# A change to a kernel

A Trainium2 kernel in raw Bass. Each change is traced through the code before it is run; then its result is given, and at the end why.

## The inputs

From the reference program:

~~~python
D_MODEL = 2048
BATCH = 1
SEQ = 256
DEPTH = 1
DEC_BATCH = 8
DEC_SEQ = 4
PAST_LEN = 2048
PAGE_SIZE = 128
ATT_HEADS = 8
KV_HEADS = 2
HEAD_DIM = 128
GROUP = ATT_HEADS // KV_HEADS
ROT_DIM = HEAD_DIM // 4
ROPE_THETA = 500000.0
IDX_HEADS = 16
IDX_DIM = 64
IDX_ROT_DIM = IDX_DIM // 4
IDX_SCALE = (IDX_HEADS ** -0.5) * (IDX_DIM ** -0.5)
TOPK_MAX = 256
Q_BLOCK = 128
SSM_WIDTH = 512
SSM_GROUP = 16
SSM_GROUPS = SSM_WIDTH // SSM_GROUP
SSM_STATE = 64
D_FF = 5504
CONV_W = 3
PLE_DIM = 256
EPS = 1e-6
ATT_Q_W = ATT_HEADS * HEAD_DIM
ATT_KV_W = KV_HEADS * HEAD_DIM
IDX_Q_W = IDX_HEADS * IDX_DIM
IN_SIZES = (ATT_Q_W, ATT_KV_W, ATT_KV_W, IDX_Q_W, IDX_DIM, IDX_HEADS, SSM_WIDTH, D_MODEL, D_MODEL)
IN_SPLITS = tuple(int(s) for s in np.cumsum(IN_SIZES)[:-1])
IN_WIDTH = int(sum(IN_SIZES))
kernel_name = "dsa_s5_gated_hybrid_step"
F32 = jnp.float32
~~~

The reference program's inputs, by name, type and shape:

~~~text
x_prompt: float32 [1, 256, 2048]
x_sample: float32 [8, 4, 2048]
cache_k: float32 [1, 160, 128, 2, 128]
cache_v: float32 [1, 160, 128, 2, 128]
cache_idx_k: float32 [1, 160, 128, 64]
state_ssm_re: float32 [1, 8, 32, 64]
state_ssm_im: float32 [1, 8, 32, 64]
state_conv: float32 [1, 8, 2, 11008]
page_table: int32 [8, 16]
p_prompt: float32 [1, 1, 256, 256]
p_sample: float32 [1, 8, 4, 256]
g_mix: float32 [1, 2048]
w_in: float32 [1, 2048, 7248]
g_q: float32 [1, 128]
g_k: float32 [1, 128]
ssm_a_re: float32 [1, 32, 64]
ssm_a_im: float32 [1, 32, 64]
ssm_log_dt: float32 [1, 32]
ssm_b_re: float32 [1, 32, 64, 16]
ssm_b_im: float32 [1, 32, 64, 16]
ssm_c_re: float32 [1, 32, 16, 64]
ssm_c_im: float32 [1, 32, 16, 64]
ssm_d: float32 [1, 512]
w_glu: float32 [1, 512, 512]
w_att_br: float32 [1, 1024, 2048]
w_ssm_br: float32 [1, 512, 2048]
w_o: float32 [1, 2048, 2048]
g_ffn: float32 [1, 2048]
w_up: float32 [1, 2048, 11008]
conv_w: float32 [1, 3, 11008]
conv_b: float32 [1, 11008]
w_down: float32 [1, 5504, 2048]
w_ple: float32 [1, 256, 2048]
g_ple: float32 [1, 2048]
g_pg: float32 [1, 2048]
w_pg: float32 [1, 2048, 2048]
~~~

## The kernel

This version passes the check below. Parts that the changes do not touch are left out, as marked.

~~~python
from contextlib import ExitStack
import numpy as np
import concourse.bass as bass
from concourse import mybir
from concourse.alu_op_type import AluOpType as ALU
ACT = mybir.ActivationFunctionType
F32 = mybir.dt.float32
F32R = mybir.dt.float32r
BF16 = mybir.dt.bfloat16
I32 = mybir.dt.int32
AX = mybir.AxisListType.X
P = 128
D = 2048
TP = 256
NB, TQ = 8, 4
TS = NB * TQ
NT = TP + TS
PAST = 2048
PAGE = 128
NPAGE = PAST // PAGE
KD = D // P
HEADS, KVH, HD = 8, 2, 128
GRP = HEADS // KVH
IH, IDIM = 16, 64
TOPK_P = min(256, TP // 4)
TOPK_S = min(256, (PAST + TQ) // 4)
G_SSM, C_SSM, N_SSM = 32, 16, 64
W_SSM = G_SSM * C_SSM
T16 = int(TP ** 0.5)
SPAIR = G_SSM // 2
FF = 5504
FT = FF // P
FG = 8
PLE = 256
EPS = 1e-6
SLOT = PAST // P
MASKED = -1.0e38
TAKEN = -3.0e38
OFF = -1.0e30
MAGIC = 12582912.0
C_Q, C_K, C_V, C_IQ, C_IK, C_U, C_GA = 0, 1024, 1280, 1536, 2560, 2640, 3152
EXT_S = 2 + TP
EXT = EXT_S + NB * (TQ + 2)
CONVN = EXT - 2
R_MIX, R_FFN, R_PG, R_PLE, R_DT, R_ARE, R_AIM, R_GQ, R_GK, R_D = 0, 16, 32, 48, 64, 80, 96, 112, 113, 114
R_ALL = R_D + W_SSM // P
TURN = 2 * np.pi
TURN_HI = 6.28125
TURN_LO = float(TURN - 6.28125)
UP_STEPS = 2 + 2 + 4 + 3 + 3
COARSE = 6144.0
HALF = 0.4999999
def constants():
    f = np.float32
    pos = np.concatenate([np.arange(TP), np.tile(PAST + np.arange(TQ), NB)]).astype(f)
    def rope(width, rot, heads):
# ... lines 57 to 67 left out
        return [np.tile(x, (heads, 1)).astype(f) for x in (cos, sin)] + [big.astype(f)]
# ... lines 69 to 78 left out
    cs = np.zeros((TS, TQ), f)
    off = np.zeros((TS, NB, TQ), f)
# ... lines 81 to 97 left out
                row = j2 * 64 + h * TQ + q
                hs[64 + h, row] = 1
                for b in range(NB):
                    wm[row, b, j2, b * TQ + q] = (IH ** -0.5) * (IDIM ** -0.5)
    c["c_heads"] = hs
    c["c_wmask"] = wm.reshape(P, 2 * NB, TS)
    times = np.tile(np.concatenate([np.arange(T16) * T16, np.arange(T16) + 1]), (P, 1))
    c["c_cols"] = np.concatenate([(np.arange(P) % 8)[:, None], np.full((P, 1), EPS), times], 1).astype(f)
    return c
class Steps:
    def __init__(self, eng, sem):
        self.eng, self.sem, self.n, self.off = eng, sem, 0, None
    def mark(self, ins):
        ins.then_inc(self.sem, 1)
        self.n += 1
        return self.n
    def wait(self):
        self.eng.wait_ge(self.sem, self.n if self.off is None else self.off + self.n)
    def link(self, ins):
        self.mark(ins)
        self.wait()
    def begin(self, i, per):
        self.base, self.per = self.n, per
        self.off = i * per
    def end(self, times):
        assert self.n - self.base == self.per, (self.n - self.base, self.per)
        self.off = None
        self.n = self.base + self.per * times
class Stream:
    SLOTS = 4
    def __init__(self):
        self.c, self.off = 0, None
        self.whole = 0
    def split(self, j=0):
        return self.count(j) - self.whole
    def slot(self, j=0):
        return (self.c + j) % self.SLOTS
    def landed(self, j=0):
        v = 16 * ((self.c + j) // self.SLOTS + 1)
        return v if self.off is None else self.off * (16 // self.SLOTS) + v
    def count(self, j=0):
        v = self.c + j + 1
        return v if self.off is None else self.off + v
    def begin(self, i, per):
        assert per % self.SLOTS == 0
        self.base, self.per, self.off = self.c, per, i * per
    def end(self, times):
        assert self.c - self.base == self.per
        self.off = None
        self.c = self.base + self.per * times
UNITS = {}
# ... lines 149 to 155 left out
U_ALL = _n
def bank(m):
    return 4 + m % 4
class Turns:
    def __init__(self):
        self.k = 0
    def next(self):
        self.k += 1
        return self.k - 1
class Pairs:
    def __init__(self):
        self.s, self.n, self.off = 0, [0, 0], None
    def before(self):
        v = self.n[self.s]
        return v if self.off is None else self.off + v
    def step(self):
        self.n[self.s] += 1
        self.s ^= 1
    def begin(self, i, per):
        self.base, self.per, self.off, self.s0 = list(self.n), per, i * per, self.s
    def end(self, times):
        assert self.s == self.s0 and all(x - y == self.per for x, y in zip(self.n, self.base))
        self.off, self.n = None, [x + self.per * times for x in self.base]
def build(nc, a, o):
    ctx = ExitStack()
    with ctx:
        def sb(name, shape, dt=F32):
            return ctx.enter_context(nc.sbuf_tensor(name, shape, dt))
        def sem(name):
            return ctx.enter_context(nc.semaphore(name))
        def both(name, n):
            with nc.sbuf_tensor(name, [P, n], F32) as plain:
                pass
            return plain, sb(name + "_r", [P, n], F32R)
        def area(x, lo, shape):
            n = int(np.prod(shape))
            names = "abcd"[:len(shape)]
            return x[:, lo:lo + n].rearrange(f"p ({' '.join(names)}) -> p {' '.join(names)}",
                                             **dict(zip(names, shape)))
# ... lines 195 to 219 left out
        x_saved = nc.dram_tensor("x_saved", (P, KD * NT), F32).ap()
        oT = sb("oT", [P, HEADS, NT])
# ... lines 222 to 231 left out
        cols = sb("cols", [P, R_ALL])
        convT = sb("convT", [P, 2 * FT, 20])
        tok = sb("tok", [P, 3, 512 + 80])
        sc = sb("sc", [P, 80])
        rstd = sb("rstd", [P, 2, NT])
        pidx = sb("pidx", [P, NB], I32)
        pidf = sb("pidf", [P, NB])
        pscore = sb("pscore", [P, 2, 2, TP])
        selb = sb("selb", [TS, PAST + TS], BF16)
        ident, turn_q, turn_i, ones = (mats[:, k, :] for k in range(4))
        ropes = area(fg, 0, (4, NT))
        cout = tok[:].rearrange("p a b -> p (a b)")[:, 0:36 * FT].rearrange("p (s f r) -> p s f r", s=2, f=FT)
        ps = ctx.enter_context(nc.psum_tensor("ps", [P, 8, 512], F32))
        landed = [sem(f"weights_landed{s}") for s in range(Stream.SLOTS)]
        used = sem("weights_used")
        out = [sem(f"products_out{s}") for s in range(2)]
        filled = sem("unit_filled")
        freed = [sem(f"unit_freed{s}") for s in range(4)]
        first_in = sem("first_constants_in")
        sined = sem("rotary_sine_part_ready")
        small_ready, trig_ready = sem("small_ready"), sem("trig_ready")
        consts_in, x_in, conv_in, small_in = sem("consts_in"), sem("x_in"), sem("conv_in"), sem("small_in")
        table_in, table_ready = sem("table_in"), sem("table_ready")
        idx_in = [sem(f"idx_keys_in{s}") for s in range(2)]
        x_ready = sem("x_transposed")
        squares, squares_used = sem("squares_ready"), sem("squares_used")
        rstd_ready = sem("root_ready")
        normed = sem("normed")
        a_out = sem("projections_out")
        head_normed, roped, tok_ready = sem("head_normed"), sem("roped"), sem("tok_ready")
        wb_ready = sem("indexer_weights_ready")
        relu_ready, relu_summed, relu_weighed = sem("relu_ready"), sem("relu_summed"), sem("relu_weighed")
        blk_scored, blk_out = sem("block_scored"), sem("block_out")
        pb_ready = sem("prompt_mask_ready")
        sb_ready = sem("sample_mask_ready")
        ssm_in, ssm_tabs = sem("ssm_in"), sem("ssm_tables_ready")
        trig_in, trig_out = sem("angles_ready"), sem("sines_ready")
        state_ready, state_used = sem("states_ready"), sem("states_used")
        y_ready, z_ready, glu_ready = sem("y_ready"), sem("z_ready"), sem("glu_ready")
        ssm_done, state_out = sem("ssm_done"), sem("state_rows_ready")
        p_max, p_exp, p_norm, p_turned = sem("p_max"), sem("p_exp"), sem("p_norm"), sem("p_turned")
        k_in, v_in = [sem(f"k_in{s}") for s in range(2)], [sem(f"v_in{s}") for s in range(2)]
        k_turned, s_scored, s_exp = sem("k_turned"), sem("s_scored"), sem("s_exp")
# ... lines 275 to 282 left out
        vec, sca = sem("vector_steps"), sem("scalar_steps")
# ... lines 284 to 295 left out
        def fill_wait(pe, m):
            if m >= 4:
                pe.wait_ge(freed[m % 4], m // 4)
        def col(r):
            return cols[:, r:r + 1]
        def rows(tt):
            return P if tt < 2 else TS
# ... lines 303 to 320 left out
        bus = area(fx, 2752, (2, NB, SPAIR, TQ))
# ... lines 322 to 331 left out
        trig = [area(fh, 1024 + k * 512, (2, TP)) for k in range(2)]
# ... lines 333 to 335 left out
        turned = area(fw, 0, (2, TP))
# ... lines 337 to 340 left out
        psc = [fw[:, 2560 + k * 256:2816 + k * 256] for k in range(2)]
# ... lines 342 to 366 left out
        C_GLU = 2 + 4 + 8 + 12 + 32
        w_in = a["w_in"][0]
        KC = KD // 2
        def load(sp, st, src, n):
            k = src.shape[0] // P
            if st.off is not None or st.c >= st.SLOTS:
                sp.wait_ge(used, st.count() - st.SLOTS)
            sp.dma_start(ring[:, st.slot(), 0:k * n].rearrange("p (k n) -> p k n", n=n),
                         src.rearrange("(k p) n -> p k n", p=P)).then_inc(landed[st.slot()], 16)
            st.c += 1
        def load_pair(sp, st, w, c0, width=256):
            for kc in range(2):
                load(sp, st, w[kc * KC * P:(kc + 1) * KC * P, bass.ds(c0, width)], width)
        def products(pe, st, pr, rhs, widths, chunks=2, kt=KC, norm=None):
            if pr.off is not None or pr.n[pr.s] > 0:
                pe.wait_ge(out[pr.s], pr.before())
            for kc in range(chunks):
                chunk(pe, st, [(2 * pr.s + n, width) for n, width in enumerate(widths)], rhs, kc * kt, kt,
                      kc == 0, kc == chunks - 1, norm)
            pr.step()
# ... lines 387 to 389 left out
            def tile(x, k, n, width):
                c = k * total + n * P
                return x[:, c:c + width]
# ... lines 393 to 408 left out
        def split_high(act, st, n=2048):
            act.wait_ge(landed[st.slot()], st.landed())
            if st.off is not None or st.c >= 2:
                act.wait_ge(used, st.count() - 2)
            nc.scalar.copy(highs[:, st.c % 2, 0:n], ring[:, st.slot(), 0:n]).then_inc(hi_ready, 1)
            st.c += 1
        def split_low(pool, st, n=2048):
            pool.wait_ge(hi_ready, st.split())
            nc.gpsimd.tensor_tensor(lows[:, st.slot(), 0:n], ring[:, st.slot(), 0:n], highs[:, st.c % 2, 0:n].bitcast(F32),
                                    ALU.subtract).then_inc(lo_ready, 1)
            st.c += 1
        def taken(eng, st, pr, chunks=2):
            s = pr.s
            eng.wait_ge(used, st.count(chunks - 1))
            st.c += chunks
            pr.step()
            return ps[:, 2 * s:2 * s + 2, 0:NT], out[s]
        def walk(st, pr, name):
            pairs, chunks = {"ikw": (1, 2), "u": (2, 2), "iq": (4, 2), "qkv": (6, 2), "gates": (16, 2),
                             "glu": (2, 1), "w_o": (8, 2)}[name]
            for _ in range(pairs):
                st.c += chunks
                pr.step()
        def conv_rows_out(eng, copy, n):
            m = UNITS["cout"] + n
            w = min(512, 2 * FF - n * 512)
            eng.wait_ge(filled, m + 1)
            if n >= 12:
                eng.wait_ge(c_stored[n // 2 % 6], 32 * (n // 2 // 6))
            copy(crow[n // 2 % 6][0:18, n % 2 * 512:n % 2 * 512 + w], ps[0:18, bank(m), 0:w]).then_inc(freed[m % 4], 1)
            eng.wait_ge(freed[m % 4], m // 4 + 1)
            eng.sem_inc(c_turned[n % 2], 1)
        block = ctx.enter_context(nc.Block())
        def ffn(eng, st, pr, up, down, more=()):
            counted = ((st, 48),) + (((pr, 16),) if pr else ()) + tuple(more)
            for j in range(FG):
# ... lines 445 to 527 left out
            def load_up(t):
                for half in range(2):
                    load(sp, st, a["w_up"][0][:, bass.ds(t * P + half * FF, P)], P)
            def load_down(t, k):
                for n in range(8):
                    load(sp, st, a["w_down"][0][bass.ds(t * P, k * P), n * 256:(n + 1) * 256], 256)
# ... lines 534 to 556 left out
        def _(pool):
            st, pl_, G = Stream(), Steps(pool, pool_steps), nc.gpsimd
            for b in range(NB):
                pool.dma_start(pidx[:, b:b + 1], a["page_table"][b].unsqueeze(1).unsqueeze(1).to_broadcast([NPAGE, 8, 1])).then_inc(table_in, 16)
            pool.wait_ge(table_ready, 1)
            rows16 = a["cache_idx_k"][0].rearrange("n (r j) d -> (n r) (j d)", j=SLOT)
            pool.wait_ge(filled, UNITS["conv"] + 4)
            def gather_idx(b):
                nc.gpsimd.indirect_dma_start(fw[:, b % 4 * 1024:(b % 4 + 1) * 1024], None, rows16,
                                             bass.IndirectOffsetOnAxis(ap=pidx[:, b:b + 1], axis=0)
                                             ).then_inc(idx_in[b // 4], 16)
# ... lines 568 to 593 left out
            def lows(n):
                for _ in range(n):
                    split_low(pool, st)
# ... lines 597 to 638 left out
            def gather_k(b):
                if b >= 2:
                    pool.wait_ge(k_used, b - 1)
                G.indirect_dma_start((fk, fh)[b % 2][:, 0:4096], None, rows_k,
                                     bass.IndirectOffsetOnAxis(ap=pidx[:, b:b + 1], axis=0)).then_inc(k_in[b % 2], 16)
            def gather_v(b):
                if b >= 2:
                    pool.wait_ge(pv_done, b - 1)
                if b % 4 == 1:
                    pool.wait_ge(s_scored, b // 4 + 1)
                G.indirect_dma_start(fr[:, b % 2 * 4096:(b % 2 + 1) * 4096], None, rows_v,
                                     bass.IndirectOffsetOnAxis(ap=pidx[:, b:b + 1], axis=0)).then_inc(v_in[b % 2], 16)
# ... lines 651 to 677 left out
        def _(act):
            st, pr, ahead = Stream(), Pairs(), Stream()
            sq = fo.rearrange("p (s n) -> p s n", s=2)
            def square_x(base, quarters=range(4)):
                for q in quarters:
                    if q >= 2:
                        act.wait_ge(squares_used, base + q - 1)
                    nc.scalar.activation(sq[:, q % 2, :], xT[:, 4 * q:4 * q + 4, :].rearrange("p k t -> p (k t)"),
                                         ACT.Square).then_inc(squares, 1)
            def root(m, x, width):
                act.wait_ge(filled, m + 1)
                nc.scalar.activation(x, ps[:, bank(m), 0:NT], ACT.Sqrt, bias=eps, scale=1.0 / width).then_inc(freed[m % 4], 1)
                act.wait_ge(freed[m % 4], m // 4 + 1)
                act.sem_inc(rstd_ready, 1)
            act.wait_ge(first_in, 32)
            def h_highs(nth, groups=range(4)):
                for q in groups:
                    act.wait_ge(h_tmp, nth * 4 + q + 1)
                    nc.scalar.copy(rh[:, q * 4 * NT:(q + 1) * 4 * NT], norm_tmp[:, q % 2, :]).then_inc(h_high, 1)
            act.wait_ge(x_ready, 12)
            square_x(0)
# ... lines 699 to 712 left out
            for j in range(12):
                if j < 10:
                    if j >= 4:
                        act.wait_ge(squares_used, 4 + j - 3)
                    nc.scalar.activation(oT[:, j % 4, :], qkvT[:, j, :], ACT.Square).then_inc(squares, 1)
                if j >= 2:
                    if j >= 6:
                        act.wait_ge(head_normed, j - 5)
                    root(UNITS["qkn"] + j - 2, oT[:, 4 + (j - 2) % 4, :], HD)
            def idx_keys(unit, b0):
                for n in range(8):
                    m = UNITS[unit] + n
                    act.wait_ge(filled, m + 1)
                    nc.scalar.copy(idxT[:, b0 + n // 2, n % 2 * 512:(n % 2 + 1) * 512], ps[:, bank(m), :]).then_inc(freed[m % 4], 1)
            idx_keys("idx", 0)
            act.wait_ge(squares_used, 14)
            for n in range(16 + 24):
# ... lines 730 to 736 left out
                elif n >= 20:
                    act.wait_ge(relu_weighed, n - 19)
                nc.scalar.activation(relu[:, n % 4, 0:w], ps[:, bank(m), 0:w], ACT.Relu).then_inc(freed[m % 4], 1)
                act.wait_ge(freed[m % 4], m // 4 + 1)
                act.sem_inc(relu_ready, 1)
            act.wait_ge(relu_weighed, 24)
# ... lines 743 to 747 left out
            def gate_pairs(i, last):
                for n in range(2):
                    if not (last and n):
                        for _ in range(2):
                            split_high(act, ahead)
                    src, free = taken(act, st, pr)
                    nc.scalar.activation(gates[:, bass.ds(i * 4 + 2 * n, 2), :], src, ACT.Sigmoid).then_inc(free, 1)
            with act.Fori(0, 7) as i:
                for x, per in ((ahead, 4), (st, 4), (pr, 1)):
                    x.begin(i, per)
                gate_pairs(i, False)
            for x in (ahead, st, pr):
                x.end(7)
            gate_pairs(7, True)
            assert ahead.c == st.c
            ahead.c += 2
            act.wait_ge(trig_in, 1)
            for k, (half, sign) in enumerate(((0, -1), (1, 1), (0, 1))):
                nc.scalar.activation(tables[:, k], angle[:, half], ACT.Sin, scale=sign * TURN).then_inc(trig_out, 1)
            U = UNITS["step"]
            scale = HD ** -0.5
            for i in range(16):
                act.wait_ge(p_max, i + 1)
                w = P * (i % 2 + 1)
                nc.scalar.activation(psc[i % 2][:, 0:w], psc[i % 2][:, 0:w], ACT.Exp, bias=sc[:, 2 + i % 2:3 + i % 2], scale=scale,
                                     accum_out=sc[:, 4 + i % 2:5 + i % 2]).then_inc(p_exp, 1)
                m = U + 6 * i + 3
                act.wait_ge(filled, m + 1)
                if i >= 2:
                    act.wait_ge(filled, U + 6 * (i - 2) + 5)
                nc.scalar.copy(ppt[i % 2][:, 0:w // P, :], ps[:, bank(m), 0:w].rearrange("p (k t) -> p k t", t=P)).then_inc(freed[m % 4], 1)
                act.wait_ge(freed[m % 4], m // 4 + 1)
                act.sem_inc(p_turned, 1)
            for q in range(4):
                act.wait_ge(y_ready, q + 1)
                nc.scalar.activation(uT[:, q, :], yt[:, q, :], ACT.Gelu_apprx_tanh).then_inc(z_ready, 1)
            for n in range(2):
                src, free = taken(act, st, pr, 1)
                nc.scalar.activation(sg[:, 2 * n:2 * n + 2, :], src, ACT.Sigmoid).then_inc(free, 1)
            act.wait_ge(glu_ready, 1)
            nc.scalar.copy(z_hi, uT).then_inc(z_high, 1)
            act.dma_start(fx[:, 0:8 * NT], x_saved[:, 0:8 * NT]).then_inc(x_back[0], 16)
            kk = Turns()
            def turn(dst, src):
                k = kk.next()
                if k % 2 == 0:
                    act.wait_ge(k_filled, k + 1)
                    nc.scalar.copy(dst, src(k % 2)).then_inc(k_freed[0], 1)
            for half in range(2):
                for b in range(4 * half, 4 * half + 4):
                    if b == 4:
                        act.wait_ge(pv_done, 4)
# ... lines 800 to 804 left out
                nc.scalar.activation(sp_[:, 0:PAST], ps[:, 4:8, :].rearrange("p k n -> p (k n)"), ACT.Exp, bias=sc[:, 11:12],
                                     scale=scale, accum_out=sc[:, 12:13]).then_inc(s_exp, 1)
                nc.scalar.activation(sp_[:, PAST:PAST + TS], ps[:, 3, 0:TS], ACT.Exp, bias=sc[:, 11:12],
                                     scale=scale, accum_out=sc[:, 13:14]).then_inc(s_exp, 1)
                for n in range(4):
                    turn(spT[:, 4 * n:4 * n + 4, :], lambda s: ps[:, s, :].rearrange("p (j n) -> p j n", j=4))
# ... lines 811 to 825 left out
            act.wait_ge(o_ready, 2)
            nc.scalar.copy(rh[:, 0:HEADS * NT], fo).then_inc(o_high, 1)
            for n in (2048, 1024):
                split_high(act, ahead, n)
            for n in range(8):
                for w in (2048, 1024) if n < 7 else (2048, 2048):
                    split_high(act, ahead, w)
                act.wait_ge(m_sum, n + 1)
                nc.scalar.copy(m_hi[:, 2 * n:2 * n + 2, :], gates[:, 2 * n:2 * n + 2, :]).then_inc(m_high, 1)
            act.wait_ge(merged, 8)
            act.dma_start(fx[:, 8 * NT:], x_saved[:, 8 * NT:]).then_inc(x_back[1], 16)
# ... lines 837 to 847 left out
            def up(t, g, j):
# ... lines 849 to 864 left out
                act.wait_ge(a_sum, t + 1)
                nc.scalar.copy(acts_hi[:, g, j, :], act_tmp[:, e, :]).then_inc(a_high, 1)
            def skip_down(t, g, k):
                last, small = k < FG, (FT - 5 * FG) * 256
                before_last = ahead.off is None and not last
                for n in range(8):
                    if not (last and n >= 6):
                        split_high(act, ahead, small if last or (before_last and n >= 6) else 2048)
                    st.c += 1
                    pr.step()
# ... lines 875 to 889 left out
            for q in range(4):
                h_highs(2, (q,))
                for n in (2 * q, 2 * q + 1):
                    s = pr.s
                    act.wait_ge(ple_filled, n + 1)
                    nc.scalar.copy(pl[:, 2 * n:2 * n + 2, :], ps[:, 2 * s:2 * s + 2, 0:NT]).then_inc(out[s], 1)
                    pr.step()
            for s in range(2):
# ... lines 898 to 907 left out
            def pg_pairs(i, last):
                for n in range(2):
                    if not (last and n):
                        for _ in range(2):
                            split_high(act, ahead)
                    src, free = taken(act, st, pr)
                    act.wait_ge(ple_ready, i * 2 + (1 + n))
                    nc.scalar.activation(sig[:, n, :, :], src, ACT.Sigmoid).then_inc(free, 1)
                    act.wait_ge(free, pr.n[pr.s ^ 1] + (0 if pr.off is None else i))
                    act.sem_inc(sig_ready, 1)
            with act.Fori(0, 3) as i:
# ... lines 919 to 925 left out
        def _(ve):
            st, pr = Stream(), Pairs()
            v = Steps(ve, vec)
            V = nc.vector
            def evac(m, dst, src):
                ve.wait_ge(filled, m + 1)
                V.tensor_copy(dst, src).then_inc(freed[m % 4], 1)
            def norm_x(nth, row, turn, low):
                ve.wait_ge(rstd_ready, nth)
                v.link(V.reciprocal(rstd[:, 0, :], rstd[:, 0, :]))
                for q in range(5):
# ... lines 937 to 943 left out
                    if q:
                        w = slice((q - 1) * 4 * NT, q * 4 * NT)
                        ve.wait_ge(h_high, 4 * turn + q)
                        V.tensor_tensor(low[:, w], norm_tmp[:, (q - 1) % 2, :], rh[:, w].bitcast(F32), ALU.subtract).then_inc(normed, 1)
            ve.wait_ge(small_in, 160)
            V.tensor_copy(small[R_DT:R_DT + SPAIR, :].rearrange("j (g n) -> j g n", g=2),
                          dt_raw.unsqueeze(2).to_broadcast([SPAIR, 2, N_SSM])).then_inc(small_ready, 1)
            m = UNITS["small"]
            evac(m, cols[:], ps[:, bank(m), 0:R_ALL])
            for n in range(12):
# ... lines 954 to 956 left out
                V.tensor_copy(xT[:, 4 * q:4 * q + 4, j * P:j * P + w],
                              ps[:, bank(m), 0:4 * w].rearrange("p (k t) -> p k t", k=4)).then_inc(freed[m % 4], 1)
                ve.wait_ge(freed[m % 4], m // 4 + 1)
                ve.sem_inc(x_ready, 1)
            ve.wait_ge(x_stored, 16)
# ... lines 962 to 995 left out
            for j in range(19):
                m, n, sin = UNITS["ropeq"] + j, P if j < 18 else IDIM, 1 if j < 10 else 3
                ve.wait_ge(filled, m + 1)
                if j >= 8:
                    ve.wait_ge(roped, j - 7)
                V.tensor_tensor(by_sine[0:n, j % 8, :], ps[0:n, bank(m), 0:NT], ropes[0:n, sin, :], ALU.mult).then_inc(freed[m % 4], 1)
                ve.wait_ge(freed[m % 4], m // 4 + 1)
                ve.sem_inc(sined, 1)
            ve.wait_ge(roped, 19)
# ... lines 1005 to 1015 left out
            for n in range(6):
                m, tt = UNITS["tok"] + n, n // 2
                w, lo, hi = rows(tt), (0, 512)[n % 2], (512, 592)[n % 2]
                evac(m, tok[0:w, tt, lo:hi], ps[0:w, bank(m), 0:hi - lo])
                ve.wait_ge(freed[m % 4], m // 4 + 1)
                ve.sem_inc(tok_ready, 1)
            m = UNITS["wb"]
            ve.wait_ge(filled, m + 1)
            V.tensor_tensor(wmask[:], ps[:, bank(m), 0:TS].unsqueeze(1).to_broadcast([P, 2 * NB, TS]), wmask[:],
                            ALU.mult).then_inc(freed[m % 4], 1)
            ve.wait_ge(freed[m % 4], m // 4 + 1)
            ve.sem_inc(wb_ready, 1)
            for tt in range(2):
# ... lines 1029 to 1052 left out
            def q_(k):
                return ssm0[:, k, :]
            are, aim = cols[:, R_ARE:R_ARE + SPAIR], cols[:, R_AIM:R_AIM + SPAIR]
            def tt(d, x, y, op):
                v.link(V.tensor_tensor(d, x, y, op))
# ... lines 1058 to 1093 left out
            def top(src, dst, k):
                for r in range(k // 8):
                    v.link(V.max(m8[0:src.shape[0]], src if r == 0 else dst))
                    v.link(V.match_replace(dst, m8[0:src.shape[0]], src if r == 0 else dst, TAKEN))
# ... lines 1098 to 1131 left out
            for n in range(2):
# ... lines 1133 to 1140 left out
                            v.mark(V.tensor_scalar(cl[p_, j0:j0 + 4, ri, g * 16:g * 16 + 16], src[p_, q, ri, :, g, :],
                                                   -1.0 if ri else 1.0, None, ALU.mult))
                v.wait()
                ve.sem_inc(freed[m % 4], 1)
            m = UNITS["ini"]
            for k in range(2):
                evac(m + k, fw[:, 2048 + k * P:2048 + (k + 1) * P], ps[:, bank(m + k), 0:P])
                ve.wait_ge(freed[(m + k) % 4], (m + k) // 4 + 1)
            ve.sem_inc(ssm_tabs, 1)
            U = UNITS["step"]
            def scores(i):
                m = U + 6 * i - 4 if i else UNITS["first"]
                w, t, k = P * (i % 2 + 1), i % 2, i % 2
                ve.wait_ge(filled, m + 1)
                if i >= 2:
                    ve.wait_ge(p_turned, i - 1)
                V.tensor_tensor_reduce(psc[k][:, 0:w], ps[:, bank(m), 0:w], pscore[:, t, 1, 0:w], 1.0, -3.0e38, ALU.add, ALU.max,
                                       accum_out=sc[:, k:k + 1]).then_inc(freed[m % 4], 1)
                ve.wait_ge(freed[m % 4], m // 4 + 1)
                V.tensor_scalar(sc[:, 2 + k:3 + k], sc[:, k:k + 1], -(HD ** -0.5), None, ALU.mult).then_inc(p_max, 1)
            def keep(i):
                m = U + 6 * i + 4
                evac(m, oT[:, i // 2, i % 2 * P:(i % 2 + 1) * P], ps[:, bank(m), 0:P])
            def normalize(i):
                k, w = i % 2, P * (i % 2 + 1)
                ve.wait_ge(p_exp, i + 1)
                v.link(V.reciprocal(sc[:, 6 + k:7 + k], sc[:, 4 + k:5 + k]))
                V.tensor_scalar(psc[k][:, 0:w], psc[k][:, 0:w], sc[:, 6 + k:7 + k], None, ALU.mult).then_inc(p_norm, 1)
            scores(0)
            by_cos, by_sin = rot
            for j in range(SPAIR):
                if j:
                    keep(j - 1)
                normalize(j)
                if j < 15:
                    scores(j + 1)
                mr = UNITS["step"] + 6 * j
                ve.wait_ge(filled, mr + 2)
                ve.wait_ge(trig_ready, j + 1)
                cs, sn = (trig[j % 2][:, k, :].unsqueeze(1).to_broadcast([P, 2, TP]) for k in range(2))
                both_ = ps[:, bank(mr):bank(mr) + 2, :]
                v.mark(V.tensor_tensor(by_cos, both_[:, :, 0:TP], cs, ALU.mult))
                v.mark(V.tensor_tensor(by_sin, both_[:, :, 0:TP], sn, ALU.mult))
                v.mark(V.tensor_copy(bus[:, :, :, j, :], both_[:, :, TP:NT].rearrange("p r (b t) -> p r b t", b=NB)))
                v.wait()
                for m in (mr, mr + 1):
                    ve.sem_inc(freed[m % 4], 1)
                v.mark(V.tensor_tensor(turned[:, 0], by_cos[:, 0], by_sin[:, 1], ALU.add))
                v.link(V.tensor_tensor(turned[:, 1], by_cos[:, 1], by_sin[:, 0], ALU.subtract))
                mag = ssmv[:, 3, j:j + 1].to_broadcast([P, TP])
                for k in range(2):
                    v.mark(V.tensor_tensor_scan(by_cos[:, k], mag, turned[:, k], 0.0, ALU.mult, ALU.add))
                v.wait()
                if j >= 2:
                    ve.wait_ge(state_used, j - 1)
                S = states[j % 2]
                v.mark(V.tensor_tensor(by_sin, by_cos, sn, ALU.mult))
                v.link(V.tensor_tensor(turned, by_cos, cs, ALU.mult))
                v.mark(V.tensor_tensor(S[:, 0], turned[:, 0], by_sin[:, 1], ALU.subtract))
                v.link(V.tensor_tensor(S[:, 1], turned[:, 1], by_sin[:, 0], ALU.add))
                ve.sem_inc(state_ready, 1)
                v.mark(V.tensor_copy(ssmv[:, 20:22, j:j + 1], S[:, :, TP - 1:TP]))
            v.wait()
            keep(15)
            assert UNITS["step"] % 2 == 0
            by_re, by_im = area(fw, 1536, (2, NB, SPAIR)), area(fw, 1792, (2, NB, SPAIR))
            both_ab = [x.unsqueeze(1).to_broadcast([P, 2, NB, SPAIR]) for x in (ssmv[:, 14, :].unsqueeze(1), ssmv[:, 15, :].unsqueeze(1))]
            for t in range(TQ):
                prev = ini if t == 0 else sst[:, :, :, :, t - 1]
                v.mark(V.tensor_tensor(by_re, both_ab[0], prev, ALU.mult))
                v.link(V.tensor_tensor(by_im, both_ab[1], prev, ALU.mult))
                v.mark(V.tensor_tensor(by_re[:, 0], by_re[:, 0], by_im[:, 1], ALU.subtract))
                v.link(V.tensor_tensor(by_re[:, 1], by_re[:, 1], by_im[:, 0], ALU.add))
                v.link(V.tensor_tensor(sst[:, :, :, :, t], by_re, bus[:, :, :, :, t], ALU.add))
            ve.sem_inc(samples_ready, 1)
            for q in range(4):
                ve.wait_ge(state_used, 16 + 4 * (q + 1))
                if q == 0:
                    ve.wait_ge(trig_ready, SPAIR)
                V.scalar_tensor_tensor(yt[:, q, :], uT[:, q, :], col(R_D + q), ps[:, q, 0:NT], ALU.mult, ALU.add).then_inc(y_ready, 1)
            m = UNITS["fin"]
            evac(m, rows_out[0:2 * SPAIR, 0, :], ps[0:2 * SPAIR, bank(m), 0:P])
            ve.wait_ge(freed[m % 4], m // 4 + 1)
            ve.sem_inc(state_out, 1)
            evac(m + 1, rows_out[:, 1:3, :], ps[:, bank(m + 1), 0:256].rearrange("p (r n) -> p r n", r=2))
            ve.wait_ge(freed[(m + 1) % 4], (m + 1) // 4 + 1)
            ve.sem_inc(state_out, 1)
            for n in range(2):
# ... lines 1229 to 1234 left out
            ve.wait_ge(z_high, 1)
            V.tensor_tensor(z_lo, uT, z_hi.bitcast(F32), ALU.subtract).then_inc(z_split, 1)
            v.link(V.memset(fi[:, 0:2048], 0.0))
            for b in range(NB):
# ... lines 1239 to 1245 left out
            def turn(dst, src):
                k = kk.next()
                if k % 2:
                    ve.wait_ge(k_filled, k + 1)
                    V.tensor_copy(dst, src(k % 2)).then_inc(k_freed[1], 1)
            ve.wait_ge(state_stored, 64)
            for half in range(2):
# ... lines 1253 to 1268 left out
                for n in range(4):
                    w = slice(512 * n, 512 * n + 512 if n < 3 else PAST + TS)
                    V.tensor_scalar(sp_[:, w], sp_[:, w], sc[:, 15:16], None, ALU.mult).then_inc(s_norm, 1)
                for n in range(4):
                    turn(spT[:, 4 * n:4 * n + 4, :], lambda s: ps[:, s, :].rearrange("p (j n) -> p j n", j=4))
                turn(spN, lambda s: ps[0:TS, s, 0:P])
                def spread(b):
                    t0 = TP + b * TQ
                    k = kk.next()
                    if k % 2:
                        ve.wait_ge(k_filled, k + 1)
                        for g in range(2):
                            ins = V.tensor_copy(oT[:, g * 4:g * 4 + 4, t0:t0 + TQ],
                                                ps[:, 1, g * 48:g * 48 + 16].rearrange("p (r t) -> p r t", t=TQ))
                        ins.then_inc(k_freed[1], 1)
# ... lines 1284 to 1293 left out
            ve.wait_ge(o_high, 1)
            V.tensor_tensor(o_lo, oT[:], o_hi.bitcast(F32), ALU.subtract).then_inc(o_split, 1)
            for n in range(8):
                s = n % 2
# ... lines 1298 to 1304 left out
                k = slice(2 * n, 2 * n + 2)
                V.tensor_tensor(m_lo[:, k, :], t0, m_hi[:, k, :].bitcast(F32), ALU.subtract).then_inc(merged, 1)
                st.c += 2
            for half in range(2):
# ... lines 1309 to 1361 left out
            def down(t, g, k):
                for n in range(8):
                    src, free = taken(ve, st, pr, 1)
                    x = xT[:, 2 * n:2 * n + 2, :]
                    V.tensor_tensor(x, x, src, ALU.add).then_inc(free, 1)
# ... lines 1367 to 1372 left out
            for n in range(2):
                m = UNITS["pt"] + n
                evac(m, pT[:, n, :], ps[:, bank(m), 0:NT])
                ve.wait_ge(freed[m % 4], m // 4 + 1)
                ve.sem_inc(ple_ready_p, 1)
            st.c += 2
# ... lines 1379 to 1395 left out
            for n in range(12):
# ... lines 1397 to 1400 left out
                evac(m, yrow[0:w, j % 2, q * 512:(q + 1) * 512], ps[0:w, bank(m), :])
                ve.wait_ge(freed[m % 4], m // 4 + 1)
                ve.sem_inc(y_turned, 1)
        @block.tensor
        def _(pe):
            st, pr = Stream(), Pairs()
            T = nc.tensor
            def square_sum(m, base):
                fill_wait(pe, m)
                for q in range(4):
                    pe.wait_ge(squares, base + q + 1)
                    for k in range(4):
                        mm = T.matmul(ps[:, bank(m), 0:NT], ones, fo[:, (q % 2) * 1152 + k * NT:(q % 2) * 1152 + (k + 1) * NT],
                                      start=(q == k == 0), stop=(q == k == 3))
                    if q < 3:
                        mm.then_inc(squares_used, 1)
                mm.then_inc(filled, 1)
                pe.wait_ge(filled, m + 1)
                pe.sem_inc(squares_used, 1)
# ... lines 1420 to 1456 left out
            for j in range(10):
                m = UNITS["qkn"] + j
                fill_wait(pe, m)
                pe.wait_ge(squares, 4 + j + 1)
                T.matmul(ps[:, bank(m), 0:NT], ones, oT[:, j % 4, :], start=True, stop=True).then_inc(filled, 1)
                pe.wait_ge(filled, m + 1)
                pe.sem_inc(squares_used, 1)
# ... lines 1464 to 1490 left out
            def idx_keys(unit, b0):
                for n in range(8):
                    m, b, jh = UNITS[unit] + n, n // 2, n % 2
                    fill_wait(pe, m)
                    if n == 0:
                        pe.wait_ge(idx_in[b0 // 4], 64)
                    for k in range(4):
                        mm = T.transpose(ps[:, bank(m), k * P:(k + 1) * P], idx_raw[:, b, 4 * jh + k, :], ident)
                    mm.then_inc(filled, 1)
# ... lines 1500 to 1512 left out
            def weigh(n):
                blk, b = n // NB, n % NB
                w = 512 if blk < 2 else TQ
                pe.wait_ge(relu_ready, 16 + n + 1)
                T.matmul(ps[0:2 * TS, blk, 0:w], wheads[:, b, :], relu[:, n % 4, 0:w], start=(b == 0),
                         stop=(b == NB - 1)).then_inc(relu_weighed, 1)
                if b == NB - 1:
                    pe.wait_ge(relu_weighed, n + 1)
                    pe.sem_inc(blk_scored, 1)
# ... lines 1522 to 1559 left out
            def c_states(j, src, t0, n):
                q, g = j // 4, 32 * (j % 4)
                for r in range(2):
                    mm = T.matmul(ps[g:g + 32, q, t0:t0 + n], cl[:, j, r, :], src(r), start=(r == 0), stop=(r == 1))
                mm.then_inc(state_used, 1)
            U = UNITS["step"]
            def scores(i, m):
                h, t = i // 2, i % 2
                fill_wait(pe, m)
                T.matmul(ps[:, bank(m), 0:P * (t + 1)], qkvT[:, h, t * P:(t + 1) * P], qkvT[:, 8 + h // GRP, 0:P * (t + 1)],
                         start=True, stop=True).then_inc(filled, 1)
            def idle_unit(m):
                fill_wait(pe, m)
                pe.wait_ge(filled, m)
                pe.sem_inc(filled, 1)
                pe.sem_inc(freed[m % 4], 1)
# ... lines 1576 to 1578 left out
            for i in range(16):
# ... lines 1580 to 1592 left out
                fill_wait(pe, m + 3)
                pe.wait_ge(p_norm, i + 1)
                for k in range(t + 1):
                    mm = T.transpose(ps[:, bank(m + 3), k * P:(k + 1) * P], psc[i % 2][:, k * P:(k + 1) * P], ident)
# ... lines 1597 to 1631 left out
            def turn():
                k = kk.next()
                if k >= 2:
                    pe.wait_ge(k_freed[k % 2], k // 2)
                return k % 2
            pe.wait_ge(qz_ready, 1)
            for m in range(UNITS["norm1"] - 4, UNITS["norm1"]):
                pe.wait_ge(freed[m % 4], m // 4 + 1)
            for half in range(2):
                if half:
# ... lines 1642 to 1649 left out
                def score(u):
                    b, g, n = u // 8, u // 4 % 2, u % 4
                    last = u % 32 >= 28
                    s = (turn0 + u % 32) % 2
                    pe.wait_ge(k_freed[s], (turn0 + u % 32) // 2 + 1)
                    mm = T.matmul(ps[:, 4 + n, :], qz[:, b, g, :], kT[:, g, n * 512:n * 512 + 512], start=False,
                                  stop=last, skip_group_check=True)
                    if n == 3:
                        mm = T.matmul(ps[:, 3, 0:TS], qz[:, b, g, :], qkvT[:, 8 + g, TP:NT], start=False,
                                      stop=last, skip_group_check=True)
                    mm.then_inc(s_free, 1)
# ... lines 1661 to 1690 left out
                def turn_rows(b):
                    s = turn()
                    pe.wait_ge(os_ready, b + 1)
                    for g in range(2):
                        mm = T.transpose(ps[:, s, g * 32:g * 32 + 32], os_[b % 2][:, g * P:(g + 1) * P], ident[0:TS, 0:TS])
                    mm.then_inc(k_filled, 1)
# ... lines 1697 to 1726 left out
            def up(t, g, j):
                if pr.off is not None or pr.n[pr.s] > 0:
                    pe.wait_ge(out[pr.s], pr.before())
                for half in range(2):
                    chunk(pe, st, [(2 * pr.s + half, P)], (h_hi, h_lo), 0, KD, True, True,
                          1 if pr.off is None and g == j == half == 0 else None)
                pr.step()
            def down(t, g, k):
                pe.wait_ge(act_ready, t + k)
                for n in range(8):
                    products(pe, st, pr, (acts_hi[:, g], acts_lo[:, g]), [P, P], 1, k)
# ... lines 1738 to 1788 left out
INPUTS = ["x_prompt", "x_sample", "cache_k", "cache_v", "cache_idx_k", "state_ssm_re", "state_ssm_im", "state_conv",
# ... lines 1790 to 1792 left out
OUTPUTS = [("y_prompt", (TP, D), (1, TP, D)), ("y_sample", (TS, D), (NB, TQ, D)),
# ... lines 1794 to 1801 left out
def kernel(**inputs):
# ... lines 1803 to 1806 left out
    for name, x in [(n, np.ascontiguousarray(inputs[n])) for n in INPUTS] + sorted(constants().items()):
        arrays[f"in_{name}"] = x
        a[name] = nc.dram_tensor(f"in_{name}", x.shape, mybir.dt.from_np(x.dtype), kind="ExternalInput").ap()
    for name, shape, _ in OUTPUTS:
        o[name] = nc.dram_tensor(f"out_{name}", shape, F32, kind="ExternalOutput").ap()
# ... lines 1812 to 1815 left out
~~~

## The check

Each version is built for the chip and then run in the instruction-level simulator with its race detector on. The run must end, and the outputs must be finite and agree with the reference within bounds. A version can fail by a data race, a semaphore race, a deadlock, NaN or inf, wrong values, a read of memory that it has not written, or a refusal by the build. The simulator fills memory that was never written with NaN and refuses most reads of bytes that still belong to an earlier tile.

## Change 1, to the kernel above

~~~diff
--- before.py
+++ after.py
@@ -113,6 +113,9 @@
         return self.n
     def wait(self):
         self.eng.wait_ge(self.sem, self.n if self.off is None else self.off + self.n)
+    def upto(self, n):
+        assert self.off is None
+        self.eng.wait_ge(self.sem, n)
     def link(self, ins):
         self.mark(ins)
         self.wait()
@@ -247,6 +250,7 @@
         out = [sem(f"products_out{s}") for s in range(2)]
         filled = sem("unit_filled")
         freed = [sem(f"unit_freed{s}") for s in range(4)]
+        bus_out = sem("samples_input_taken")
         first_in = sem("first_constants_in")
         sined = sem("rotary_sine_part_ready")
         small_ready, trig_ready = sem("small_ready"), sem("trig_ready")
@@ -766,11 +770,21 @@
                 nc.scalar.activation(tables[:, k], angle[:, half], ACT.Sin, scale=sign * TURN).then_inc(trig_out, 1)
             U = UNITS["step"]
             scale = HD ** -0.5
+            def keep(i):
+                m = U + 6 * i + 4
+                act.wait_ge(filled, m + 1)
+                nc.scalar.copy(oT[:, i // 2, i % 2 * P:(i % 2 + 1) * P], ps[:, bank(m), 0:P]).then_inc(freed[m % 4], 1)
             for i in range(16):
                 act.wait_ge(p_max, i + 1)
                 w = P * (i % 2 + 1)
                 nc.scalar.activation(psc[i % 2][:, 0:w], psc[i % 2][:, 0:w], ACT.Exp, bias=sc[:, 2 + i % 2:3 + i % 2], scale=scale,
                                      accum_out=sc[:, 4 + i % 2:5 + i % 2]).then_inc(p_exp, 1)
+                m = U + 6 * i
+                act.wait_ge(filled, m + 2)
+                nc.scalar.copy(bus[:, :, :, i, :], ps[:, bank(m):bank(m) + 2, TP:NT].rearrange("p r (b t) -> p r b t", b=NB)
+                               ).then_inc(bus_out, 1)
+                if i:
+                    keep(i - 1)
                 m = U + 6 * i + 3
                 act.wait_ge(filled, m + 1)
                 if i >= 2:
@@ -778,6 +792,7 @@
                 nc.scalar.copy(ppt[i % 2][:, 0:w // P, :], ps[:, bank(m), 0:w].rearrange("p (k t) -> p k t", t=P)).then_inc(freed[m % 4], 1)
                 act.wait_ge(freed[m % 4], m // 4 + 1)
                 act.sem_inc(p_turned, 1)
+            keep(15)
             for q in range(4):
                 act.wait_ge(y_ready, q + 1)
                 nc.scalar.activation(uT[:, q, :], yt[:, q, :], ACT.Gelu_apprx_tanh).then_inc(z_ready, 1)
@@ -1156,37 +1171,35 @@
                     ve.wait_ge(p_turned, i - 1)
                 V.tensor_tensor_reduce(psc[k][:, 0:w], ps[:, bank(m), 0:w], pscore[:, t, 1, 0:w], 1.0, -3.0e38, ALU.add, ALU.max,
                                        accum_out=sc[:, k:k + 1]).then_inc(freed[m % 4], 1)
+                return m
+            def limit(m, k):
                 ve.wait_ge(freed[m % 4], m // 4 + 1)
                 V.tensor_scalar(sc[:, 2 + k:3 + k], sc[:, k:k + 1], -(HD ** -0.5), None, ALU.mult).then_inc(p_max, 1)
-            def keep(i):
-                m = U + 6 * i + 4
-                evac(m, oT[:, i // 2, i % 2 * P:(i % 2 + 1) * P], ps[:, bank(m), 0:P])
-            def normalize(i):
-                k, w = i % 2, P * (i % 2 + 1)
-                ve.wait_ge(p_exp, i + 1)
-                v.link(V.reciprocal(sc[:, 6 + k:7 + k], sc[:, 4 + k:5 + k]))
-                V.tensor_scalar(psc[k][:, 0:w], psc[k][:, 0:w], sc[:, 6 + k:7 + k], None, ALU.mult).then_inc(p_norm, 1)
-            scores(0)
+            limit(scores(0), 0)
             by_cos, by_sin = rot
             for j in range(SPAIR):
-                if j:
-                    keep(j - 1)
-                normalize(j)
-                if j < 15:
-                    scores(j + 1)
                 mr = UNITS["step"] + 6 * j
+                k, w = j % 2, P * (j % 2 + 1)
+                cs, sn = (trig[k][:, x, :].unsqueeze(1).to_broadcast([P, 2, TP]) for x in range(2))
+                both_ = ps[:, bank(mr):bank(mr) + 2, 0:TP]
+                ve.wait_ge(p_exp, j + 1)
+                inverse = v.mark(V.reciprocal(sc[:, 6 + k:7 + k], sc[:, 4 + k:5 + k]))
                 ve.wait_ge(filled, mr + 2)
                 ve.wait_ge(trig_ready, j + 1)
-                cs, sn = (trig[j % 2][:, k, :].unsqueeze(1).to_broadcast([P, 2, TP]) for k in range(2))
-                both_ = ps[:, bank(mr):bank(mr) + 2, :]
-                v.mark(V.tensor_tensor(by_cos, both_[:, :, 0:TP], cs, ALU.mult))
-                v.mark(V.tensor_tensor(by_sin, both_[:, :, 0:TP], sn, ALU.mult))
-                v.mark(V.tensor_copy(bus[:, :, :, j, :], both_[:, :, TP:NT].rearrange("p r (b t) -> p r b t", b=NB)))
+                v.mark(V.tensor_tensor(by_cos, both_, cs, ALU.mult))
+                v.upto(inverse)
+                V.tensor_scalar(psc[k][:, 0:w], psc[k][:, 0:w], sc[:, 6 + k:7 + k], None, ALU.mult).then_inc(p_norm, 1)
+                products_ = v.mark(V.tensor_tensor(by_sin, both_, sn, ALU.mult))
+                m = scores(j + 1) if j < 15 else None
+                v.upto(products_)
+                v.mark(V.tensor_tensor(turned[:, 0], by_cos[:, 0], by_sin[:, 1], ALU.add))
+                v.mark(V.tensor_tensor(turned[:, 1], by_cos[:, 1], by_sin[:, 0], ALU.subtract))
+                ve.wait_ge(bus_out, j + 1)
+                for x in (mr, mr + 1):
+                    ve.sem_inc(freed[x % 4], 1)
+                if j < 15:
+                    limit(m, (j + 1) % 2)
                 v.wait()
-                for m in (mr, mr + 1):
-                    ve.sem_inc(freed[m % 4], 1)
-                v.mark(V.tensor_tensor(turned[:, 0], by_cos[:, 0], by_sin[:, 1], ALU.add))
-                v.link(V.tensor_tensor(turned[:, 1], by_cos[:, 1], by_sin[:, 0], ALU.subtract))
                 mag = ssmv[:, 3, j:j + 1].to_broadcast([P, TP])
                 for k in range(2):
                     v.mark(V.tensor_tensor_scan(by_cos[:, k], mag, turned[:, k], 0.0, ALU.mult, ALU.add))
@@ -1201,7 +1214,6 @@
                 ve.sem_inc(state_ready, 1)
                 v.mark(V.tensor_copy(ssmv[:, 20:22, j:j + 1], S[:, :, TP - 1:TP]))
             v.wait()
-            keep(15)
             assert UNITS["step"] % 2 == 0
             by_re, by_im = area(fw, 1536, (2, NB, SPAIR)), area(fw, 1792, (2, NB, SPAIR))
             both_ab = [x.unsqueeze(1).to_broadcast([P, 2, NB, SPAIR]) for x in (ssmv[:, 14, :].unsqueeze(1), ssmv[:, 15, :].unsqueeze(1))]
~~~

### Trace

1. The diff, hunk by hunk.
- `Steps.upto(n)`: new method, waits on the step semaphore for an absolute count.
- New semaphore `bus_out`.
- ScalarE: new `keep(i)` copies PSUM unit `U+6i+4` to `oT` and increments `freed[m % 4]`. The loop gains a copy of `ps[:, bank(m):bank(m)+2, TP:NT]` into `bus[:, :, :, i, :]` with `m = U+6i`, incrementing `bus_out`, then `keep(i-1)`.
- ScalarE: `keep(15)` after the loop.
- VectorE: `scores` is split into `scores` and `limit`; `keep` and `normalize` are removed. The loop is reordered, the `bus` copy is gone, and `ve.wait_ge(bus_out, j + 1)` precedes the frees of `mr`, `mr+1`.
- VectorE: the final `keep(15)` is removed.

2. Names and operands. `U` is defined on ScalarE before the new `keep`. The copies read fp32 PSUM and write fp32 SBUF, which ScalarE may do. The `bus` source is `[P, 2, NB, TQ]` and matches `bus[:, :, :, i, :]`. On VectorE `both_` is `[P, 2, TP]`, a single PSUM input beside `cs` or `sn`. `scores` returns `m`, and `limit(m, (j+1) % 2)` uses the same parity as `k = i % 2` inside `scores(j+1)`. `upto` runs in a Python loop with no `v.begin` printed around it. The semaphore count grows by one; the full list is partly left out, so no total is formed.

3. Units and banks. `bank(m) = 4 + m % 4`, and `U` is even by the assert. Let `r = U % 4`, either 0 or 2. Then `mr = U + 6j` is even. With r = 0: j = 0 gives banks 4 and 5, j = 1 gives 6 and 7, j = 2 gives 4 and 5, j = 15 (`6*15 = 90`, `90 % 4 = 2`) gives 6 and 7. With r = 2 the pairs swap. The ScalarE copy uses `m = U + 6i`, so for i = j it reads the same two banks as `both_`.

4. Who reads banks `mr`, `mr+1` and when? ScalarE, trip i:
- waits `p_max >= i+1`
- Exp with `.then_inc(p_exp, 1)`
- waits `filled >= m+2`
- copies columns 256..287 of both banks, all 128 partitions.

VectorE, trip j:
- waits `p_exp >= j+1`
- reciprocal
- waits `filled >= mr+2` and `trig_ready >= j+1`
- `tensor_tensor(by_cos, both_, cs)` reads columns 0..255 of the same banks, all 128 partitions
- later `by_sin` reads them again.

5. Is there any order between those reads? ScalarE's copy depends on `p_max >= i+1`. That increment comes from `limit`, issued in VectorE trip i-1 (before the loop for i = 0), so it precedes trip i's `by_cos`. It does not place the copy after the VectorE reads. In the other direction, VectorE waits on `p_exp`, which the Exp increments, and the Exp comes before the copy. The wait on `trig_ready` has its producer in lines not printed, and no printed line ties it to `bus_out`. The only wait on `bus_out` is `ve.wait_ge(bus_out, j + 1)`, which stands after both products. So the copy and the two products share no edge in either direction.

6. Trip 0 by hand. `p_exp` reaches 1 and `filled` reaches `U+2`. ScalarE is released into its copy of banks 4 and 5 (r = 0). VectorE is released by the same two events into the reciprocal and then `by_cos` on banks 4 and 5. The same pattern repeats at j = 7 (banks 6 and 7) and at j = 15. In the passing version all three reads were VectorE instructions, so no second engine touched those banks between `filled` and `freed`.

7. Do disjoint columns or read-against-read make it safe? The Trainium skill, page "PSUM — Partial Sum Buffer", states that two different engines on the same bank and 32-partition quadrant at once raise `PSUM_COLLISION`. It includes a ScalarE read against a VectorE read, and disjoint columns of the bank, and tells authors to guard by bank and quadrant rather than by address. Both accesses here span all four quadrants of the same two banks. The suspicion stands as an unordered bank conflict on every trip.

8. The release of those banks. `freed` for `mr`, `mr+1` is incremented after `v.upto(products_)`, which means `by_sin` completed. The count also covers the earlier `by_cos` mark. The increment also follows `bus_out >= j+1`. TensorE's refill is therefore ordered behind all three readers.

9. Same-engine chains on VectorE.
- The scale of `psc[k]` reads `sc[:, 6+k]` after `v.upto(inverse)`. The previous marks were drained by the link before `state_ready`, except the `ssmv` copy, which is earlier in the queue.
- `turned` is written after `v.upto(products_)`.
- The scans overwrite `by_cos` after `v.wait()`, which covers both `turned` marks.
- `by_cos` of trip j is written after trip j-1's readers were linked.
- `limit` waits `freed[m % 4] >= m//4 + 1` for unit `U+6j+2`, whose residue differs from those of `mr` and `mr+1`, so the two manual increments cannot satisfy it.

10. `scores(j+1)` writes `psc[(j+1)%2]` after `p_turned >= j`. That follows ScalarE's `ppt` copy of trip j-1, which follows TensorE's transposes reading that buffer. It writes `sc[:, k]` after the previous `limit` of that parity, whose `p_max` has been observed through `p_exp`.

11. `keep` on ScalarE. `keep(i-1)` waits for unit `U+6i-2` to be filled, which `filled >= U+6i+2` already implies, so it does not block. Its `freed` slot is residue `(U+6i-2) % 4`, shared with unit `U+6i+2`. TensorE fills that unit only after `fill_wait` sees this increment, so the counts stay in sequence. VectorE's `scores(i+1)` waits on that fill, while ScalarE's `keep(i-1)` needs only `p_max >= i+1`, already given. No cycle arises from the printed lines; TensorE's loop body is partly left out.

12. Moved writers. `bus` is read by the sample recurrence after `bus_out >= 16` was waited at j = 15, which orders it. `oT` from `keep(15)` is read much later, by ScalarE's `rh` copy and by VectorE after `o_high`. ScalarE's later increments such as `z_high` lie between, and `keep(15)` precedes the wait on `y_ready` without depending on it.

13. Weighing. Counts, shapes and wait chains hold, and no deadlock follows from the printed lines. The one fault is the ScalarE `bus` copy and VectorE's `by_cos` and `by_sin` products reading the same two PSUM banks with no semaphore between them, present from trip 0 and independent of schedule. The forecast is a data race reported as a PSUM bank conflict. The remaining doubt is whether the detector flags two reads of disjoint columns.

Verdict before the run: it fails with a data race (chance of passing: 22 in 100).

### Result

The version failed with a data race.

~~~text
PsumBankConflict: PSUM bank conflict (core 0): DVE READ(ps) and the earlier Activation READ(ps) both use PSUM bank 6, partitions 0-31, and nothing orders them: the earlier instruction is Activation instruction #167 and engine DVE is only synchronized with Activation instructions through #166.
Prior Instruction I-1840 : ACT TensorCopy wait:S[unit_filled]>=120 out=[dt.float32@x_set+2752:[[4608, 128], [64, 16], [1, 4]]] in=[dt.float32@ps_set+3328:[[4096, 128], [512, 2], [1, 32]]]  update:S[samples_input_taken]++1
Current Instruction I-4021 : DVE TensorTensor wait:S[trig_ready]>=1 out=[dt.float32@h_set+2304:[[4608, 128], [1, 512]]] in=[dt.float32@ps_set+3072:[[4096, 128], [512, 2], [1, 256]], dt.float32@h_set+1024:[[4608, 128], [0, 2], [1, 256]]] op=AluOpType.mult  update:S[vector_steps]++1
~~~

## Trying a fix

Step 5 found this. In the message, I-1840 is ScalarE's `bus` copy and I-4021 is VectorE's `by_cos` product, meeting in bank 6 at trip 0. The `bus_out` wait must precede both products; placed there, it needs no new semaphore.

~~~diff
--- before.py
+++ after.py
@@ -1187,4 +1187,5 @@
                 ve.wait_ge(filled, mr + 2)
                 ve.wait_ge(trig_ready, j + 1)
+                ve.wait_ge(bus_out, j + 1)
                 v.mark(V.tensor_tensor(by_cos, both_, cs, ALU.mult))
                 v.upto(inverse)
@@ -1195,5 +1196,4 @@
                 v.mark(V.tensor_tensor(turned[:, 0], by_cos[:, 0], by_sin[:, 1], ALU.add))
                 v.mark(V.tensor_tensor(turned[:, 1], by_cos[:, 1], by_sin[:, 0], ALU.subtract))
-                ve.wait_ge(bus_out, j + 1)
                 for x in (mr, mr + 1):
                     ve.sem_inc(freed[x % 4], 1)
~~~

Both products now follow the completed ScalarE copy, and the two `freed` increments still follow all three reads. The copy needs only `p_max`, already given by `limit`, and the same `filled` count that VectorE awaits, so the earlier wait closes no cycle. No count changes. The remaining risk is a fault hidden behind the first one, around `upto` or the moved `oT` writes; the printed chains order both, so a pass is likely. Chance of passing: 87 in 100.

The patched version passed the check.

The run confirms that waiting for `bus_out` before both products ends the conflict; the patched version was not run on a chip. It is a cure that gives up overlap between the `bus` copy and the products. "must precede both products" is too strong: a copy held until after them is ordered too. "needs only `p_max`" omits ScalarE's earlier waits. "the printed chains order both" rests for `oT` partly on left-out lines.

## Why change 1 failed

The deciding rule comes from the Trainium skill, "PSUM — Partial Sum Buffer": two engines must not access one bank and quadrant at once, even as two reads of disjoint columns. In the original kernel VectorE made all three reads itself, so no second engine touched those banks between `filled` and `freed`. A run on a chip would be harmed where the reads overlap: that page reports `PSUM_COLLISION` and mostly wrong data for the colliding readers (not run for this kernel).

The trace in hindsight. Steps 5 and 7 decided it, and both hold.

Step 11 is false in "needs only `p_max >= i+1`": `keep(i-1)` also stands behind `act.wait_ge(filled, m + 2)`, that is `filled >= U+6i+2`. Step 6 worked with r = 0 ("banks 4 and 5"); the message gives `U = 118`, so trip 0 uses banks 6 and 7, and j = 7 (unit 160) uses 4 and 5. Its "released by the same two events" leaves out `ve.wait_ge(trig_ready, j + 1)`, on which `by_cos` also waits, as the message shows.

The first result settles step 13's doubt: the detector flags the two reads. Steps 5 (`trig_ready` producer), 8 (TensorE's refill), 11 (TensorE loop) and 12 (`fo` taken as `oT`) rested on left-out lines. The patched version passed, so no second fault showed.

To carry over. When a PSUM access moves to another engine, list every other engine's access to the same bank and 32-partition quadrants between fill and free, and find the wait or chain of waits that orders each pair. A shared wait on the producer, disjoint columns or read-only access does not order them.
